# A change to a kernel

A Trainium2 kernel in raw Bass. Each change is traced through the code before it is run; then its result is given, and at the end why.

## The inputs

From the reference program:

~~~python
D_MODEL = 1024
BATCH = 1
SEQ = 256
DEPTH = 1
HEAD_DIM = 64
N_HEADS_MOBA = 8
N_HEADS_SB = 8
MOBA_WIDTH = N_HEADS_MOBA * HEAD_DIM
SB_WIDTH = N_HEADS_SB * HEAD_DIM
N_BRANCHES = 2
IN_WIDTH = 3 * MOBA_WIDTH + 3 * SB_WIDTH + N_BRANCHES * D_MODEL
MOBA_BLOCK = 256
MOBA_TOPK = 3
MOBA_Q_CHUNK = 16
SB_Q_BLOCK = 128
D_FF = 2816
CONV_WIDTH = 3
REL_BUCKETS = 32
REL_MAX_DIST = 128
NORM_EPS = 1e-6
NEG_INF = -1e30
DEPTH_2 = 2
GRID_W = 64
CTX_LEN = 256
EPS = 1e-6
A_WIDTH = D_MODEL // 2
A_CONV_W = 31
B_GROUPS = 4
B_WIDTH = D_MODEL // 2
B_GROUP_DIM = B_WIDTH // B_GROUPS
C_WIDTH = D_MODEL // 2
C_CONV_W = 3
N_Q_HEADS = (D_MODEL // 2) // HEAD_DIM
N_KV_HEADS = max(N_Q_HEADS // 4, 1)
Q_GROUP = N_Q_HEADS // N_KV_HEADS
ATT_WIDTH = N_Q_HEADS * HEAD_DIM
KV_WIDTH = N_KV_HEADS * HEAD_DIM
WINDOW = 128
BLOCK = 128
ROPE_BASE = 10000.0
NEG_INF_2 = -1e30
EVEN_IN = 3 * A_WIDTH + 2 * B_WIDTH
EVEN_MIX = A_WIDTH + B_WIDTH
ODD_MIX = C_WIDTH + ATT_WIDTH
def setup_inputs(seed=0):
    out = dict(first_inputs(seed))
    for name, value in second_inputs(seed + 1).items():
        if name != "x":
            out[name + "_2"] = value
    return out
def setup_inputs(seed=0):
    import zlib
    import numpy as np
    out = dict(_drawn_inputs(seed))
    spreads = {}
    factors = {'b_conv': 4.628,
     'ctx_2': 16.248,
     'c_ctx_2': 7.575,
     'e_norm_2': 8.0,
     'e_b_mod_2': 5.238,
     'e_a_conv_b_2': 8.0,
     'e_a_ln_g_2': 8.0,
     'e_a_ln_b_2': 8.0,
     'e_a_pw_b_2': 8.0,
     'o_norm_2': 7.673,
     'o_b_mod_2': 3.637,
     'o_sink_2': 8.0,
     'final_norm_2': 8.43}
    for name, (base, spread) in spreads.items():
        noise = np.random.default_rng([zlib.crc32(name.encode()), seed]).standard_normal(out[name].shape)
        drawn = base * np.exp(spread * noise) if base else spread * noise
        out[name] = __import__('jax').numpy.asarray(drawn.astype(out[name].dtype))
    for name, factor in factors.items():
        out[name] = (out[name] * factor).astype(out[name].dtype)
    return out
~~~

## The kernel

This version passes the check below. Parts that the changes do not touch are left out, as marked.

~~~python
import numpy as np
from contextlib import ExitStack
import concourse.bass as bass
from concourse import mybir
F32 = mybir.dt.float32
F32R = mybir.dt.float32r
BF16 = mybir.dt.bfloat16
ALU = mybir.AluOpType
ACT = mybir.ActivationFunctionType
AX_X = mybir.AxisListType.X
P = 128
T = 256
D = 1024
KT = D // P
HD = 64
NH = 8
FF_STEPS = 11
CHUNK = 2048
RAW = 4
SPL = 3
EPS = 1e-6
NEG = -1e30
BIG = 3.0e38
QK = 0.125
LIN_QKV, LIN_GATE, LIN_BR, LIN_OUT, LIN_FFN = 0, 12, 20, 24, 28
LIN_EIN = LIN_FFN + 3 * FF_STEPS
LIN_PW = LIN_EIN + 10
LIN_EOUT = LIN_PW + 1
LIN_OIN = LIN_EOUT + 4
LIN_OOUT = LIN_OIN + 13
N_LIN = LIN_OOUT + 4
OIN_PARTS = {u: [(u, 0), (u, 1)] if u < 4 else [(4 + (u - 4) // 2, u % 2)] for u in range(16)}
OIN_CHUNK = {u: parts[-1][0] for u, parts in OIN_PARTS.items() if parts[-1][1] == 1}
MOD_FIRST = 8
N_MOD = 48
LIN_OPEN = 1
ADA_SC_M, ADA_SH_M, ADA_GT_M, ADA_SH_F, ADA_SC_F, ADA_GT_F = 0, 4, 8, 12, 16, 20
E_SC, E_SH, E_GT, O_SC, O_SH, O_GT = 24, 28, 32, 36, 40, 44
CONV_W = 31
CONV_VECTOR = {2: [(0, 0, 13)], 3: [(0, 13, 25)], 4: [(0, 25, 31), (2, 0, 4)], 5: [(2, 4, 16)], 6: [(2, 16, 28)],
               7: [(2, 28, 31), (3, 0, 14)], 8: [(3, 14, 31)]}
CONV_SCALAR = {2: [(1, 0, 7)], 3: [(1, 7, 14)], 4: [(1, 14, 21)], 5: [(1, 21, 28)], 6: [(1, 28, 31), (3, 0, 6)],
               7: [(3, 6, 17)], 8: [(3, 17, 28)], 9: [(3, 28, 31)]}
PRODS = 3
def stream_order():
    order = [("lin", 0)] + [("mod", m) for m in range(MOD_FIRST)]
    m = MOD_FIRST
    for j in range(LIN_BR + 3):
        order += [("lin", j)] if j else []
        n = int(j % 3 == 2) if j < LIN_GATE else 0 if j == LIN_GATE else 2 if j < LIN_BR - 1 else 1
        order += [("mod", m + k) for k in range(n)]
        m += n
    order += [("lin", j) for j in range(LIN_BR + 3, LIN_FFN + 1)]
    order += [("mod", m), ("lin", LIN_FFN + 1)]
    m += 1
    for i in range(FF_STEPS - 1):
        j = LIN_FFN + 2 + 3 * i
        order += [("lin", j), ("lin", j + 1), ("mod", m), ("lin", j + 2)]
        m += 1
    order += [("lin", LIN_EIN - 1)]
    for j in range(LIN_EIN, N_LIN):
        n = int(LIN_EIN + 2 <= j < LIN_EIN + 4 or LIN_EOUT < j < LIN_EOUT + 4 or LIN_OIN + 4 <= j < LIN_OIN + 8)
        order += [("mod", m + k) for k in range(n)]
        m += n
        order += [("lin", j)]
    assert m == N_MOD
    return order
ORDER = stream_order()
RAW_OF_LIN = [0] * N_LIN
RAW_OF_MOD = [0] * N_MOD
for _r, (_kind, _n) in enumerate(ORDER):
    (RAW_OF_LIN if _kind == "lin" else RAW_OF_MOD)[_n] = _r
VEC_SIZES = [("mod_bias", 4 * N_MOD), ("g_mix", 8), ("g_ffn", 8), ("g_final", 8),
# ... lines 74 to 76 left out
VEC = {}
# ... lines 78 to 81 left out
N_VEC = _at
# ... lines 83 to 87 left out
def mod_col(m, t, v):
    return 4 * m + 2 * t + v
def build(nc, xs_d, cond_d, vec_d, rel_d, w_d, fw_d, c0_d, c1_d, c2_d, c3_d, diff_d, out_d):
    ctx = ExitStack()
    with ctx:
        def sb(name, shape, dt=F32):
            return ctx.enter_context(nc.sbuf_tensor(name, shape, dt))
        sems = {}
        def sem(name):
            if name not in sems:
                sems[name] = ctx.enter_context(nc.semaphore(name))
            return sems[name]
# ... lines 100 to 116 left out
        arena = sb("arena", [P, 10496])
        att = sb("att", [P, 7 * 384])
        rstd = sb("rstd", [P, 2 * T])
        bank = [ctx.enter_context(nc.psum_tensor(f"bank{i}", [P, 512], F32)) for i in range(4)]
        wide = ctx.enter_context(nc.psum_tensor("wide", [P, 4, 512], F32))
# ... lines 122 to 129 left out
        TREV = 3
# ... lines 131 to 145 left out
        UW = T + 30
        u_pad = arena[:, 0:4 * 2 * UW].rearrange("p (t s n) -> p t s n", t=4, s=2)
        b_val = arena[:, 2304:4352].rearrange("p (t n) -> p t n", n=512)
        sgate = arena[:, 4352:8448].rearrange("p (t n) -> p t n", n=512)
        conv = arena[:, 8448:10496].rearrange("p (t n) -> p t n", n=512)
        ln_tmp = arena[:, 0:2048].rearrange("p (t n) -> p t n", n=512)
        glu = arena[:, 4352:5376].rearrange("p (t n) -> p t n", n=512)
        y_b = b_val
        four = [att[:, 0:512], att[:, 512:1024]]
        conv_prod = [att[:, 1024 + 512 * n:1536 + 512 * n] for n in range(PRODS)]
        q_raw = arena[:, 0:1024]
        q_rot = arena[:, 1024:2048].rearrange("p (t n) -> p t n", n=T)
        k_all = arena[:, 2048:2560]
        k_raw = arena[:, 2560:2816]
        v_tok = arena[:, 3072:3584].rearrange("p (t n) -> p t n", n=P)
        rot_tmp = arena[:, 3584:4608]
        ccx = arena[:, 4608:4608 + 4 * 258].rearrange("p (t n) -> p t n", n=258)
        cb = arena[:, 5696:6720].rearrange("p (t n) -> p t n", n=T)
        cg_ag = arena[:, 6720:8768].rearrange("p (t n) -> p t n", n=T)
        y_c = arena[:, 0:1024].rearrange("p (t n) -> p t n", n=T)
        c3 = arena[:, 9472:9472 + N_C3]
        rope_cos, rope_sin, swap, band = c3[:, 0:256], c3[:, 256:512], c3[:, 512:640], c3[:, 640:896]
        w_prob = [att[:, 0:512], att[:, 512:1024]]
        w_pt = [att[:, 1024:1536], att[:, 1536:2048]]
        def col(name, i):
            return vec[:, bass.ds(VEC[name] + i, 1)]
        def modc(m, t, v=0):
            return modv[:, mod_col(m, t, v):mod_col(m, t, v) + 1]
        def shift_col(base, k, v=0):
            return modc(base + k // 2, k % 2, v)
        def conv_part(t, k, engine):
            acc, src = conv[:, t, :].rearrange("p (s n) -> p s n", s=2), u_pad[:, t, :, k:k + T]
            if t == 3:
                s = 0 if engine == "vector" else 1
                acc, src = acc[:, s, :], src[:, s, :]
            return acc, src
        def mod_row(base, v):
            return modv[:, 4 * base:4 * base + 16].rearrange("p (k v) -> p k v", v=2)[:, :, v]
        class Steps:
            def __init__(self, eng, name):
                self.eng, self.sem, self.base, self.off = eng, sem(name), 0, 0
            def mark(self, ins):
                self.base += 1
                ins.then_inc(self.sem, 1)
            def value(self):
                return self.off + self.base
            def wait(self):
                self.eng.wait_ge(self.sem, self.value())
            def enter(self, i, per):
                self.off, self.per, self.start = i * per, per, self.base
            def leave(self, count):
                assert self.base - self.start == self.per, (self.base, self.start, self.per)
                self.base = self.start + self.per * count
                self.off = 0
        NORMS = {"mix": (0, 0, 0, (ADA_SH_M, 0), 0), "even_ctx": (1, 1, 24, (E_SH, 1), 24),
# ... lines 201 to 203 left out
        def square_tmp(name):
            return gain_sq if name == "odd_ctx" else norm_tmp
        def squares_before(n):
            return KT * (n + (n > 3))
        block = ctx.enter_context(nc.Block())
        @block.sync
        def _(sp):
            def load(r, slot, freed=None):
                if freed is not None:
                    sp.wait_ge(sem("lo_done" if freed[0] == "lin" else "mod_done"), freed[1] + 1)
                src = w_d[bass.ds(r, 1), :, :].rearrange("a p n -> (a p) n")
                sp.dma_start(raw[:, slot, :], src).then_inc(sem(f"arrived{slot}"), 16)
            for r in range(MOD_FIRST + 4):
                load(r, r % RAW, ORDER[r - RAW] if r >= RAW else None)
# ... lines 218 to 236 left out
        def _(pool):
            pool.memset(zeros[:, :], 0.0).then_inc(sem("zeros_set"), 1)
            for h in range(NH):
                pool.wait_ge(sem("sb_ln"), h + 1)
                pool.wait_ge(sem("sb_relu"), h + 1)
                nc.gpsimd.tensor_tensor(sb_r, sb_r, sb_t, ALU.add).then_inc(sem("sb_sum"), 1)
                pool.wait_ge(sem("sb_sum"), h + 1)
                nc.gpsimd.tensor_tensor(sb_r, sb_r, past, ALU.mult).then_inc(sem("sb_kept"), 1)
            def product(c):
                pool.wait_ge(sem("gelu_done"), c + 1)
                pool.wait_ge(sem("value_conv"), c + 1)
                nc.gpsimd.tensor_tensor(cv, cv, cg, ALU.mult).then_inc(sem("ffn_mult"), 1)
                pool.wait_ge(sem("g_hi_done"), c + 1)
                nc.gpsimd.tensor_tensor(g_lo[:, :, :], cv, g_hi[:, :, :].bitcast(F32), ALU.subtract).then_inc(sem("g_lo_done"), 1)
            product(0)
            with pool.Fori(0, FF_STEPS - 1) as i:
                product(i + 1)
            pool.wait_ge(sem("ffn_down_evac"), 8)
            pool.memset(u_pad[:, :, :, 0:15], 0.0).then_inc(sem("pads_set"), 1)
            pool.memset(u_pad[:, :, :, 15 + T:UW], 0.0).then_inc(sem("pads_set"), 1)
            n = 0
            for t in (1, 3):
                pool.wait_ge(sem("conv_opened"), 1 if t == 1 else 2)
                for k in range(1, CONV_W):
                    acc, _ = conv_part(t, k, "scalar")
                    pool.wait_ge(sem("prod_ready"), n + 1)
                    if n:
                        pool.wait_ge(sem("prod_used"), n)
                    prod = conv_prod[n % PRODS]
                    prod = prod.rearrange("p (s n) -> p s n", s=2) if t == 1 else prod[:, 0:T]
                    nc.gpsimd.tensor_tensor(acc, acc, prod, ALU.add).then_inc(sem("prod_used"), 1)
                    n += 1
            for g in range(4):
                pool.wait_ge(sem("y_b_raw"), g + 1)
                pool.wait_ge(sem("ein_evac"), 10)
                nc.gpsimd.tensor_tensor(y_b[:, g, :], y_b[:, g, :], sgate[:, 4 + g, :], ALU.mult).then_inc(sem("y_b"), 1)
        @block.scalar
        def _(act):
            me = Steps(act, "act_steps")
            act.dma_start(cond_ada, bass.AP(cond_d.tensor, 0, [[0, P], [1, D]])).then_inc(sem("cond_ada_loaded"), 16)
            act.dma_start(rel[0:32, :], rel_d).then_inc(sem("rel_loaded"), 16)
# ... lines 278 to 281 left out
            def split(j, slot=None, rslot=None, arrived=None):
                if isinstance(j, int):
                    if j >= N_LIN:
                        return
                    r = RAW_OF_LIN[j]
                    slot, rslot, arrived = j % SPL, r % RAW, 16 * (r // RAW + 1)
                act.wait_ge(sem(f"arrived{rslot}"), arrived)
                if not isinstance(j, int) or j >= SPL:
                    act.wait_ge(sem("lin_done"), LIN_OPEN + j - (SPL - 1))
                nc.scalar.copy(w_hi[:, slot, :], raw[:, rslot, :]).then_inc(sem("hi_done"), 1)
            preloads = []
            def preload(func):
                preloads.append(func)
                c = 39 + len(preloads)
                me.mark(nc.scalar.activation(small[:, c:c + 1], eps_col, func))
            def squares(name, ready):
                n, s = NORMS[name][:2]
                preload(ACT.Ln)
                for k in range(KT):
                    for sname, v in ready(k):
                        act.wait_ge(sem(sname), v)
                    nc.scalar.activation(square_tmp(name)[:, k, :], xs[:, k, s * T:(s + 1) * T],
                                         ACT.Square).then_inc(sem("squares"), 1)
            def rstd_of(name):
                n, s = NORMS[name][:2]
                act.wait_ge(sem("sumsq"), n + 1)
                out = rstd[:, s * T:(s + 1) * T]
                me.mark(nc.scalar.activation(out, bank[2 + s][:, s * T:(s + 1) * T], ACT.Ln, bias=EPS_AP, scale=1.0 / D))
                me.wait()
                nc.scalar.activation(out, out, ACT.Exp, scale=-0.5).then_inc(sem("rstd_ready"), 1)
            def shift_hi(name):
                n, s, _, (sh, v), before = NORMS[name]
                for k in range(KT):
                    act.wait_ge(sem("normed"), before + k + 1)
                    nc.scalar.activation(h_hi[:, k, s * T:(s + 1) * T], norm_tmp[:, k, :], ACT.Identity,
                                         bias=shift_col(sh, k, v), scale=1.0).then_inc(sem("norm_hi"), 1)
            eps_col = small[:, 63:64]
            eps2_col = small[:, 59:60]
            EPS_AP = eps_col
# ... lines 321 to 328 left out
            def load_trev(h):
                act.dma_start(trev[:, h % TREV, :], bass.AP(diff_d.tensor, 384 * h, [[1, P], [1, T]])
                              ).then_inc(sem(f"trev_loaded{h % TREV}"), 16)
# ... lines 332 to 344 left out
                    act.wait_ge(sem("lin_done"), LIN_OPEN + j + 1)
# ... lines 346 to 350 left out
            for h in range(NH + 1):
# ... lines 352 to 380 left out
                if h:
                    act.wait_ge(sem("sb_min"), h)
                    if h >= 2:
                        act.wait_ge(sem("pv_done"), h - 1)
                    nc.scalar.activation(aw, sb_e, ACT.Exp, scale=QK).then_inc(sem("aw_ready"), 1)
                if h < NH:
                    me.wait()
                    nc.scalar.activation(sb_t, sb_t, ACT.Ln, bias=1.0).then_inc(sem("sb_ln"), 1)
                    if h:
                        act.wait_ge(sem("e_done"), h)
                    nc.scalar.activation(sb_r, wide[:, 2, 0:384], ACT.Relu, scale=QK).then_inc(sem("sb_relu"), 1)
                    split(j + 2)
                if h < NH:
                    act.wait_ge(sem("lin_done"), LIN_OPEN + j + 1)
# ... lines 395 to 422 left out
            def conv_first(which, dst, c):
                for t in range(2):
                    tile = 2 * c + t + (22 if which else 0)
                    nc.scalar.activation(dst[:, t, :], bank[which][:, t * T:(t + 1) * T], ACT.Identity,
                                         bias=col("b_conv", tile), scale=col("w_conv", 88 + tile)).then_inc(sem("tap2"), 1)
            split(LIN_FFN + 2)
            act.wait_ge(sem("lin_done"), LIN_OPEN + LIN_FFN + 1)
            conv_first(0, cv, 0)
            split(LIN_FFN + 3)
            act.wait_ge(sem("lin_done"), LIN_OPEN + LIN_FFN + 2)
# ... lines 433 to 441 left out
                act.wait_ge(sem("lin_done"), LIN_OPEN + j + 1)
# ... lines 443 to 445 left out
                act.wait_ge(sem("lin_done"), LIN_OPEN + j + 2)
# ... lines 447 to 451 left out
                act.wait_ge(sem("lin_done"), LIN_OPEN + j + 3)
# ... lines 453 to 455 left out
            for k in range(KT):
                act.wait_ge(sem("ffn_down_evac"), k + 1)
                nc.scalar.activation(norm_tmp[:, k, :], xs[:, k, 0:T], ACT.Square).then_inc(sem("squares"), 1)
                nc.scalar.activation(gain_sq[:, k, :], xs[:, k, 0:T], ACT.Square,
                                     scale=col("g_final", k)).then_inc(sem("squares"), 1)
            act.wait_ge(sem("sumsq"), 4)
            nc.scalar.activation(rstd[:, 0:T], bank[2][:, 0:T], ACT.Ln, bias=EPS_AP,
                                 scale=1.0 / D).then_inc(sem("sumsq_read"), 1)
            act.wait_ge(sem("both_sums"), 1)
            me.mark(nc.scalar.activation(rstd2, rstd2, ACT.Ln, bias=eps2_col, scale=1.0 / D))
            me.wait()
            me.mark(nc.scalar.activation(rstd2, rstd2, ACT.Exp, scale=-0.5))
            nc.scalar.activation(rstd[:, 0:T], rstd[:, 0:T], ACT.Exp, scale=-0.5).then_inc(sem("rstd_ready"), 1)
            shift_hi("even_x")
            shift_hi("even_ctx")
# ... lines 471 to 473 left out
            def chunk_banks(i):
                b = 2 * (i % 2)
                return wide[:, b:b + 2, :]
            def fourier_evac(g):
                for s in range(2):
                    act.wait_ge(sem("four_a"), 2 * g + s + 1)
                    if g:
                        act.wait_ge(sem("four_b"), g)
                    nc.scalar.copy(four[s], bank[2 * s][:, :]).then_inc(sem("four_ready"), 1)
            def fourier_out(g):
                act.wait_ge(sem("four_b"), g + 1)
                nc.scalar.copy(y_b[:, g, :], bank[1][:, :]).then_inc(sem("y_b_raw"), 1)
            n_prod = 0
            for i in range(10):
                split(LIN_EIN + i + 2)
                for t, k0, k1 in CONV_SCALAR.get(i, ()):
                    act.wait_ge(sem("glu_done"), 1 if t == 1 else 2)
                    act.wait_ge(sem("pads_set"), 2)
                    for k in range(k0, k1):
                        acc, src = conv_part(t, k, "scalar")
                        if k == 0:
                            nc.scalar.activation(acc, src, ACT.Identity, bias=col("a_conv_b", t),
                                                 scale=col("a_conv_w", t)).then_inc(sem("conv_opened"), 1)
                            continue
                        if n_prod >= PRODS:
                            act.wait_ge(sem("prod_used"), n_prod - PRODS + 1)
                        prod = conv_prod[n_prod % PRODS]
                        prod = prod.rearrange("p (s n) -> p s n", s=2) if t == 1 else prod[:, 0:T]
                        nc.scalar.activation(prod, src, ACT.Copy,
                                             scale=col("a_conv_w", 4 * k + t)).then_inc(sem("prod_ready"), 1)
                        n_prod += 1
                act.wait_ge(sem("lin_done"), LIN_OPEN + LIN_EIN + i + 1)
                src = chunk_banks(i)
                if i < 4 and i % 2 == 0:
                    ins = nc.scalar.copy(u_pad[:, i:i + 2, :, 15:15 + T], src.rearrange("p t (s n) -> p t s n", s=2))
                elif i < 4:
                    if i == 3:
                        act.wait_ge(sem("glu_done"), 1)
                    ins = nc.scalar.activation(glu, src, ACT.Sigmoid)
                elif i < 6:
                    ins = nc.scalar.copy(b_val[:, 2 * (i - 4):2 * (i - 4) + 2, :], src)
                else:
                    t = 2 * (i - 6)
                    ins = nc.scalar.activation(sgate[:, t:t + 2, :], src, ACT.Silu)
                ins.then_inc(sem("ein_evac"), 1)
                if i >= 7:
                    fourier_out(i - 7)
                if i >= 6:
                    fourier_evac(i - 6)
            fourier_out(3)
            preload(ACT.Ln)
            for t in range(4):
                act.wait_ge(sem("centered"), t + 1)
                nc.scalar.activation(ln_tmp[:, t, :], conv[:, t, :], ACT.Square).then_inc(sem("ln_squares"), 1)
            act.wait_ge(sem("ln_sumsq"), 1)
            me.mark(nc.scalar.activation(rstd[:, :], bank[3][:, :], ACT.Ln, bias=EPS_AP, scale=1.0 / 512))
            me.wait()
            nc.scalar.activation(rstd[:, :], rstd[:, :], ACT.Exp, scale=-0.5).then_inc(sem("ln_rstd"), 1)
            preload(ACT.Silu)
            silu_at = []
            for t in range(5):
# ... lines 535 to 539 left out
                if t:
                    act.wait_ge(me.sem, silu_at[t - 1])
                    nc.scalar.copy(h_hi[:, t - 1, :], conv[:, t - 1, :]).then_inc(sem("u_hi"), 1)
            split(LIN_PW + 2)
            for t in range(4):
                act.wait_ge(sem("y_a"), t + 1)
                nc.scalar.copy(h_hi[:, 4 + t, :], ln_tmp[:, t, :]).then_inc(sem("y_hi"), 1)
            act.wait_ge(sem("lin_done"), LIN_OPEN + LIN_PW + 1)
# ... lines 548 to 563 left out
                act.wait_ge(sem("lin_done"), LIN_OPEN + j + 1)
# ... lines 565 to 570 left out
            def window_pt(u):
                act.wait_ge(sem("wt_done"), u + 1)
                if u >= 2:
                    act.wait_ge(sem("wpv_done"), u - 1)
                nc.scalar.copy(w_pt[u % 2], bank[2 + u % 2][:, :]).then_inc(sem("wpt_ready"), 1)
            for u in range(18):
# ... lines 577 to 579 left out
                if u < 16:
# ... lines 581 to 587 left out
                    nc.scalar.activation(small[:, 33 + 2 * (u % 2):34 + 2 * (u % 2)], nb, ACT.Exp, scale=1.0,
                                         bias=col("sink", t + 4 * b)).then_inc(sem("wexp"), 1)
                if c is not None:
                    act.wait_ge(sem("lin_done"), LIN_OPEN + LIN_OIN + 3 + c + 1)
                    src = wide[:, c % 2, :].rearrange("p (t n) -> p t n", n=T)
                    if c < 4 and c % 2 == 0:
                        nc.scalar.copy(ccx[:, c:c + 2, 1:1 + T], src).then_inc(sem("oin_evac"), 1)
                    elif c in (4, 5):
                        nc.scalar.copy(cb[:, 2 * c - 8:2 * c - 6, :], src).then_inc(sem("oin_evac"), 1)
                    elif c >= 6:
                        nc.scalar.copy(cg_ag[:, 2 * (c - 6):2 * (c - 6) + 2, :], src).then_inc(sem("oin_evac"), 1)
                if 1 <= u < 17:
                    window_pt(u - 1)
# ... lines 601 to 613 left out
        def _(dve):
# ... lines 615 to 623 left out
                    dve.wait_ge(sem("lin_done"), LIN_OPEN + j - (SPL - 1))
# ... lines 625 to 635 left out
            def mods_before(j):
                r, mods = RAW_OF_LIN[j] - 1, []
                while r > MOD_FIRST and ORDER[r][0] == "mod":
                    mods.insert(0, ORDER[r][1])
                    r -= 1
                return mods
            def mod_static(m, j):
                r = RAW_OF_MOD[m]
                mod(m, r % RAW, 16 * (r // RAW + 1), j, j % SPL)
            def split(j, slot=None, rslot=None, mod_before=None, done=0):
                if isinstance(j, int):
                    if j >= N_LIN:
                        return
                    slot, rslot = j % SPL, RAW_OF_LIN[j] % RAW
                if isinstance(j, int):
                    for mod_before in mods_before(j)[done:]:
                        mod_static(mod_before, j)
                    mod_before = (mods_before(j) or [None])[-1]
                if mod_before is not None:
                    dve.wait_ge(sem("mod_done"), mod_before + 1)
                dve.wait_ge(sem("hi_done"), j + 1)
                nc.vector.tensor_tensor(w_lo[:, slot, :], raw[:, rslot, :], w_hi[:, slot, :].bitcast(F32),
                                        ALU.subtract).then_inc(sem("lo_done"), 1)
            def coefficients(at, gain, scale_cols):
                nc.vector.scalar_tensor_tensor(coef[:, at:at + 8], scale_cols, 1.0, vec[:, VEC[gain]:VEC[gain] + 8],
                                               ALU.add, ALU.mult).then_inc(sem("coef_ready"), 1)
            batches = []
            def mod_bias(m0, m1):
                one = m0 < E_SC or m0 >= O_GT
                dve.wait_ge(sem("mod_done"), m1)
                a, b = 4 * m0, 4 * m1
                dst, bias = modv[:, a:b], vec[:, VEC["mod_bias"] + a:VEC["mod_bias"] + b]
                if one:
                    dst, bias = (z.rearrange("p (c v) -> p c v", v=2)[:, :, 0] for z in (dst, bias))
                nc.vector.tensor_tensor(dst, dst, bias, ALU.add).then_inc(sem("mod_biased"), 1)
                batches.append(m1)
                dve.wait_ge(sem("mod_biased"), len(batches))
            def norm(name, coefs_before, rstd_of=None):
                n, s, at, (sh, v), before = NORMS[name]
                if rstd_of is None:
                    rstd_of = rstd[:, s * T:(s + 1) * T]
                dve.wait_ge(sem("rstd_ready"), n + 1)
                dve.wait_ge(sem("coef_ready"), coefs_before)
                for k in range(KT + 2):
                    if k < KT:
                        nc.vector.scalar_tensor_tensor(norm_tmp[:, k, :], xs[:, k, s * T:(s + 1) * T],
                                                       coef[:, at + k:at + k + 1], rstd_of,
                                                       ALU.mult, ALU.mult).then_inc(sem("normed"), 1)
                    if k >= 2:
                        dve.wait_ge(sem("norm_hi"), before + k - 1)
                        nc.vector.scalar_tensor_tensor(h_lo[:, k - 2, s * T:(s + 1) * T], norm_tmp[:, k - 2, :],
                                                       shift_col(sh, k - 2, v),
                                                       h_hi[:, k - 2, s * T:(s + 1) * T].bitcast(F32),
                                                       ALU.add, ALU.subtract).then_inc(sem("norm_lo"), 1)
            nc.vector.memset(rel[32:33, :], 1.0).then_inc(sem("rel_one"), 1)
            nc.vector.memset(small[:, 59:60], EPS * EPS).then_inc(sem("eps_set"), 1)
# ... lines 692 to 747 left out
            for i in range(4):
                split(LIN_BR + i + 2)
                n, two = i // 2, i % 2
                dve.wait_ge(sem("lin_done"), LIN_OPEN + LIN_BR + i + 1)
# ... lines 752 to 756 left out
                if not two:
                    nc.vector.tensor_tensor(m, src, g, ALU.mult).then_inc(sem("br_evac"), 1)
                else:
                    if n:
                        dve.wait_ge(sem("mixed"), n)
                    nc.vector.tensor_tensor(mix2, src, g, ALU.mult).then_inc(sem("br_evac"), 1)
                    dve.wait_ge(sem("br_evac"), i + 1)
                    nc.vector.tensor_tensor(m, m, mix2, ALU.add).then_inc(sem("mixed"), 1)
                    dve.wait_ge(sem("mixed_hi"), n + 1)
                    nc.vector.tensor_tensor(h_lo[:, 4 * n:4 * n + 4, 0:T], m.rearrange("p (k n) -> p k n", n=T),
                                            h_hi[:, 4 * n:4 * n + 4, 0:T].bitcast(F32),
                                            ALU.subtract).then_inc(sem("mixed_lo"), 1)
            for i in range(4):
                split(LIN_OUT + i + 2)
                dve.wait_ge(sem("lin_done"), LIN_OPEN + LIN_OUT + i + 1)
                for t in range(2):
                    k = 2 * i + t
                    nc.vector.scalar_tensor_tensor(xs[:, k, 0:T], bank[i % 2][:, t * T:(t + 1) * T], shift_col(ADA_GT_M, k),
                                                   xs[:, k, 0:T], ALU.mult, ALU.add).then_inc(sem("out_evac"), 1)
            norm("ffn", 2)
            def conv_taps(which, dst, c):
# ... lines 778 to 783 left out
                for t in range(2):
# ... lines 785 to 787 left out
                    if t == 0:
                        me.mark(ins)
                ins.then_inc(sem("gate_conv" if which else "value_conv"), 1)
            split(LIN_FFN + 2)
            conv_taps(0, cv, 0)
# ... lines 793 to 813 left out
            for k in range(KT):
# ... lines 815 to 818 left out
                        dve.wait_ge(sem("lin_done"), LIN_OPEN + LIN_EIN)
                nc.vector.scalar_tensor_tensor(xs[:, k, 0:T], wide[:, k // 2, (k % 2) * T:(k % 2 + 1) * T],
                                               shift_col(ADA_GT_F, k), xs[:, k, 0:T], ALU.mult,
                                               ALU.add).then_inc(sem("ffn_down_evac"), 1)
            dve.wait_ge(sem("sumsq"), 4)
            me.mark(nc.vector.tensor_copy(rstd2, bank[3][:, 0:T]))
            me.wait()
            dve.wait_ge(sem("sumsq_read"), 1)
            nc.vector.scalar_tensor_tensor(rstd2, bank[2][:, 0:T], EPS, rstd2, ALU.mult, ALU.add).then_inc(sem("both_sums"), 1)
            norm("even_x", 5, rstd_of=rstd2)
            norm("even_ctx", 5)
            taps = 0
            for i in range(10):
                split(LIN_EIN + i + 2)
                if i == 0:
                    for k in range(KT):
                        nc.vector.scalar_tensor_tensor(xs[:, k, 0:T], xs[:, k, 0:T], col("g_final", k), rstd[:, 0:T],
                                                       ALU.mult, ALU.mult).then_inc(sem("final_scaled"), 1)
                if i in (2, 4):
                    dve.wait_ge(sem("ein_evac"), i)
                    dst = u_pad[:, i - 2:i, :, 15:15 + T]
                    nc.vector.tensor_tensor(dst, dst, glu.rearrange("p t (s n) -> p t s n", s=2),
                                            ALU.mult).then_inc(sem("glu_done"), 1)
                for t, k0, k1 in CONV_VECTOR.get(i, ()):
                    dve.wait_ge(sem("glu_done"), 1 if t == 0 else 2)
                    dve.wait_ge(sem("pads_set"), 2)
                    for k in range(k0, k1):
                        acc, src = conv_part(t, k, "vector")
                        if k == 0:
                            ins = nc.vector.tensor_scalar(acc, src, col("a_conv_w", t), col("a_conv_b", t), ALU.mult, ALU.add)
                        else:
                            dve.wait_ge(sem("conv_tap"), taps)
                            ins = nc.vector.scalar_tensor_tensor(acc, src, col("a_conv_w", 4 * k + t), acc, ALU.mult, ALU.add)
                        ins.then_inc(sem("conv_tap"), 1)
                        taps += 1
            dve.wait_ge(sem("ln_sum"), 1)
            for t in range(4):
                nc.vector.scalar_tensor_tensor(conv[:, t, :], bank[2][:, :], -1.0 / 512, conv[:, t, :],
                                               ALU.mult, ALU.add).then_inc(sem("centered"), 1)
            dve.wait_ge(sem("ln_rstd"), 1)
            for t in range(6):
                if t < 4:
                    nc.vector.tensor_tensor(conv[:, t, :], conv[:, t, :], rstd[:, :], ALU.mult).then_inc(sem("ln_scaled"), 1)
                if t >= 2:
                    dve.wait_ge(sem("u_hi"), t - 1)
                    nc.vector.tensor_tensor(h_lo[:, t - 2, :], conv[:, t - 2, :], h_hi[:, t - 2, :].bitcast(F32),
                                            ALU.subtract).then_inc(sem("u_lo"), 1)
            for t in range(4):
# ... lines 867 to 869 left out
                    dve.wait_ge(sem("lin_done"), LIN_OPEN + LIN_PW + 1)
                nc.vector.scalar_tensor_tensor(ln_tmp[:, t, :], wide[:, t, :], col("pw_b", t), sgate[:, t, :],
                                               ALU.add, ALU.mult).then_inc(sem("y_a"), 1)
                dve.wait_ge(sem("y_hi"), t + 1)
                nc.vector.tensor_tensor(h_lo[:, 4 + t, :], ln_tmp[:, t, :], h_hi[:, 4 + t, :].bitcast(F32),
# ... lines 875 to 880 left out
            for i in range(4):
                split(LIN_EOUT + i + 2)
                dve.wait_ge(sem("lin_done"), LIN_OPEN + LIN_EOUT + i + 1)
                for t in range(2):
                    for s in range(2):
# ... lines 886 to 889 left out
                        nc.vector.scalar_tensor_tensor(xs[:, k, c], wide[:, 2 * (i % 2) + t, c], shift_col(E_GT, k, s),
                                                       xs[:, k, c], ALU.mult, ALU.add).then_inc(sem("eout_evac"), 1)
            mod_bias(36, 44)
            coefficients(32, "o_norm", mod_row(O_SC, 0))
# ... lines 894 to 909 left out
            me.wait()
            nc.vector.tensor_tensor(q_rot.rearrange("p t n -> p (t n)"), q_raw, rot_tmp, ALU.add).then_inc(sem("roped"), 1)
            me.mark(nc.vector.tensor_tensor(k_raw, k_raw, rope_cos, ALU.mult))
            dve.wait_ge(sem("roped"), 1)
            me.mark(nc.vector.tensor_tensor(rot_tmp[:, 0:T], bank[2][:, 0:T], rope_sin, ALU.mult))
            me.wait()
            nc.vector.tensor_tensor(k_all[:, 0:T], k_raw, rot_tmp[:, 0:T], ALU.add).then_inc(sem("roped"), 1)
            for u in range(16):
                c = OIN_CHUNK.get(u)
# ... lines 919 to 927 left out
                    dve.wait_ge(sem("lin_done"), LIN_OPEN + LIN_OIN + 3 + c + 1)
# ... lines 929 to 965 left out
            for i in range(4):
                split(LIN_OOUT + i + 2)
                dve.wait_ge(sem("lin_done"), LIN_OPEN + LIN_OOUT + i + 1)
                for t in range(2):
                    k = 2 * i + t
                    nc.vector.scalar_tensor_tensor(xs[:, k, 0:T], bank[i % 2][:, t * T:(t + 1) * T], shift_col(O_GT, k),
                                                   xs[:, k, 0:T], ALU.mult, ALU.add).then_inc(sem("oout_evac"), 1)
            dve.wait_ge(sem("rstd_ready"), 7)
            for k in range(KT):
# ... lines 975 to 977 left out
        def _(pe):
            mm = nc.tensor.matmul
            ident, ones = c0[:, 0:P], c0[:, P:2 * P]
            def triple(out, w, x, start, stop, skip=False):
                for n, (a, b) in enumerate(((0, 0), (0, 1), (1, 0))):
                    last = mm(out, w[a], x[b], start=start and n == 0, stop=stop and n == 2, skip_group_check=skip)
                return last
            def whl(slot, a, n):
                return w_hi[:, slot, a:a + n], w_lo[:, slot, a:a + n]
            def hhl(k, a, n):
                return h_hi[:, k, a:a + n], h_lo[:, k, a:a + n]
            def features(j, slot, outs, a, n, order=None, ready=None):
                pe.wait_ge(sem("lo_done"), j + 1)
                order = order or [(k, k) for k in range(KT)]
                for m in range(2):
                    for i, (k, hk) in enumerate(order):
                        if ready and m == 0:
                            ready(hk)
                        last = triple(outs[m], whl(slot, 256 * k + P * m, P), hhl(hk, a, n), i == 0, i == KT - 1)
                last.then_inc(sem("lin_done"), 1)
            def tokens(j, slot, outs, a):
                pe.wait_ge(sem("lo_done"), j + 1)
                for m in range(2):
                    for k in range(KT):
                        last = triple(outs[m], hhl(k, a + P * m, P), whl(slot, 256 * k, 256), k == 0, k == KT - 1)
                last.then_inc(sem("lin_done"), 1)
            def halves(b):
                return b[:, 0:T], b[:, T:2 * T]
            def sum_squares(name):
                n, s = NORMS[name][:2]
                if n and s == 0:
                    pe.wait_ge(sem("rstd_ready"), n)
                for k in range(KT):
                    pe.wait_ge(sem("squares"), squares_before(n) + k + 1)
                    last = mm(bank[2 + s][:, s * T:(s + 1) * T], ones, square_tmp(name)[:, k, :], start=(k == 0), stop=(k == KT - 1))
                    if n == 0 and k == 0:
                        last.then_inc(sem("lin_done"), LIN_OPEN)
                last.then_inc(sem("sumsq"), 1)
            def tile_ready(name):
                return lambda k: pe.wait_ge(sem("norm_lo"), NORMS[name][4] + k + 1)
# ... lines 1018 to 1022 left out
            def qkv_step(i, n):
                j = 6 * i + n
                if not isinstance(i, int) or j >= 2:
                    pe.wait_ge(sem("proj_evac"), j - 1)
                if n < 4:
                    features(j, n % SPL, halves(bank[n % 2]), 0, T, ready=tile_ready("mix") if j == 0 else None)
                else:
                    tokens(j, n % SPL, halves(bank[n % 2]), 0)
# ... lines 1031 to 1033 left out
            def q_of(h, branch, a, b):
                t, p0 = h // 2, HD * (h % 2)
                return proj[p0:p0 + HD, 6 * branch + t // 2, (t % 2) * T + a:(t % 2) * T + b]
            def k_of(h, branch, a, b):
                t, p0 = h // 2, HD * (h % 2)
                return proj[p0:p0 + HD, 6 * branch + 2 + t // 2, (t % 2) * T + a:(t % 2) * T + b]
            def v_of(h, branch, m):
                return proj[:, 6 * branch + 4 + h // 4, m * T + (h % 4) * HD:m * T + (h % 4 + 1) * HD]
            def weighted_values(h):
                pe.wait_ge(sem("pt_ready"), h + 1)
                pe.wait_ge(sem("aw_ready"), h + 1)
                if h >= 2 and h % 2 == 0:
                    pe.wait_ge(sem("att_lo"), h // 2)
                p0 = HD * (h % 2)
                for branch, w in ((0, pt[h % 2]), (1, aw)):
                    c = branch * T
                    mm(wide[p0:p0 + HD, 3, c:c + T], v_of(h, branch, 0), w[:, 0:T], start=True, stop=False)
                    last = mm(wide[p0:p0 + HD, 3, c + P:c + T], v_of(h, branch, 1), w[:, T:T + P], start=False, stop=True)
                last.then_inc(sem("pv_done"), 1)
            pe.wait_ge(sem("proj_evac"), 12)
            pe.wait_ge(sem("c1_loaded"), 16)
            def transposed_probs(h):
                pe.wait_ge(sem("prob_ready"), h + 1)
                if h:
                    pe.wait_ge(sem("pt_ready"), h)
                nc.tensor.transpose(wide[:, 1, 0:128], prob[:, 0:128], ident)
                nc.tensor.transpose(wide[:, 1, 128:256], prob[:, 128:256], ident)
                nc.tensor.transpose(wide[:, 1, 256:384], prob[:, 256:384], ident).then_inc(sem("pt_done"), 1)
            def stick_exponents(h):
                pe.wait_ge(sem("sb_kept"), h + 1)
                if h:
                    pe.wait_ge(sem("sb_min"), h)
                e = bank[2]
                mm(e[:, 0:256], k_of(h, 1, 0, 128), q_of(h, 1, 0, 256), start=True, stop=False)
                mm(e[:, 0:256], tri8, sb_r[:, 0:256], start=False, stop=False)
                mm(e[:, 128:256], all8, sb_r[:, 256:384], start=False, stop=True)
                mm(e[:, 256:384], k_of(h, 1, 128, 256), q_of(h, 1, 128, 256), start=True, stop=False)
                mm(e[:, 256:384], tri8, sb_r[:, 256:384], start=False, stop=True).then_inc(sem("e_done"), 1)
# ... lines 1072 to 1107 left out
                last.then_inc(sem("lin_done"), 1)
# ... lines 1109 to 1119 left out
            def down(j, slot, c):
                pe.wait_ge(sem("lo_done"), j + 1)
                pe.wait_ge(sem("g_lo_done"), c + 1)
                for k in range(2):
                    for m in range(KT):
                        last = triple(wide[:, m // 2, (m % 2) * T:(m % 2 + 1) * T], whl(slot, 1024 * k + P * m, P),
                                      (g_hi[:, k, :], g_lo[:, k, :]), False, True, skip=True)
                last.then_inc(sem("lin_done"), 1)
# ... lines 1128 to 1154 left out
            def fourier_a(g):
                if g:
                    pe.wait_ge(sem("four_ready"), 2 * g)
                else:
                    pe.wait_ge(sem("fold_ready"), 2)
                    pe.wait_ge(sem("ein_evac"), 6)
                for s in range(2):
                    for lt in range(2):
                        last = mm(bank[2 * s][:, lt * T:(lt + 1) * T], b_val[:, g, s * T + lt * P:s * T + (lt + 1) * P],
                                  fold[:, g, :, :].rearrange("p c n -> p (c n)"), start=True, stop=True)
                    last.then_inc(sem("four_a"), 1)
            def fourier_b(g):
                pe.wait_ge(sem("four_ready"), 2 * g + 2)
                if g:
                    pe.wait_ge(sem("y_b_raw"), g)
                for s in range(2):
                    for q, (part, table) in enumerate(((0, cos_l), (1, sin_l))):
                        for lt in range(2):
                            last = mm(bank[1][:, s * T:(s + 1) * T], four[s][:, lt * T + part * P:lt * T + (part + 1) * P],
                                      table[:, lt, :], start=(q == 0 and lt == 0), stop=(q == 1 and lt == 1))
                last.then_inc(sem("four_b"), 1)
# ... lines 1176 to 1179 left out
                    pe.wait_ge(sem("ein_evac"), i - 1)
# ... lines 1181 to 1189 left out
                                last = triple(wide[:, m, s * T:(s + 1) * T], whl(j % SPL, 256 * k + P * m, P),
                                              hhl(k, s * T, T), k == 0, k == KT - 1)
                    last.then_inc(sem("lin_done"), 1)
                if i >= 7:
                    fourier_b(i - 7)
                if i >= 6:
                    fourier_a(i - 6)
            fourier_b(3)
            pe.wait_ge(sem("four_ready"), 8)
            for n, t in enumerate((0, 2, 1, 3)):
                if t != 1:
                    pe.wait_ge(sem("conv_tap"), CONV_W * {0: 1, 2: 2, 3: 3}[t])
                if t in (1, 3):
                    pe.wait_ge(sem("prod_used"), (CONV_W - 1) * (1 if t == 1 else 2))
                last = mm(bank[2][:, :], ones, conv[:, t, :], start=(n == 0), stop=(n == 3))
            last.then_inc(sem("ln_sum"), 1)
            for t in range(4):
                pe.wait_ge(sem("ln_squares"), t + 1)
                last = mm(bank[3][:, :], ones, ln_tmp[:, t, :], start=(t == 0), stop=(t == 3))
            last.then_inc(sem("ln_sumsq"), 1)
            pe.wait_ge(sem("lo_done"), LIN_PW + 1)
            pe.wait_ge(sem("ein_evac"), 10)
            for m in range(4):
                for k in range(4):
# ... lines 1214 to 1240 left out
            last.then_inc(sem("lin_done"), 1)
# ... lines 1242 to 1261 left out
                    last.then_inc(sem("lin_done"), 1)
# ... lines 1263 to 1266 left out
            def unit(u):
                return (u // 2) % 4, u // 8, u % 2
# ... lines 1269 to 1329 left out
    scale = 1.0 / np.sqrt(T * P)
# ... lines 1331 to 1348 left out
def k8(w):
    n = w.shape[1] // 256
    return list(w.reshape(8, P, n, 256).transpose(2, 1, 0, 3).reshape(n, P, CHUNK))
def transposed(w):
    n = w.shape[1] // 256
    return list(w.T.reshape(n, 2, P, 1024).transpose(0, 2, 1, 3).reshape(n, P, CHUNK))
def k4(w):
    n = w.shape[1] // 512
    return list(w.reshape(4, P, n, 512).transpose(2, 1, 0, 3).reshape(n, P, CHUNK))
def k2(w):
    n = w.shape[0] // 256
    return list(w.reshape(n, 2, P, 1024).transpose(0, 2, 1, 3).reshape(n, P, CHUNK))
def tiles(v):
    return v.reshape(-1, P).T
def rows(m):
    return np.concatenate([tiles(r) for r in m], 1)
def kernel(**inputs):
# ... lines 1366 to 1410 left out
    bias = [ba[D:2 * D], ba[:D], ba[2 * D:3 * D], ba[3 * D:4 * D], ba[4 * D:5 * D], ba[5 * D:]]
    for b in (a["e_b_mod_2"][0], a["o_b_mod_2"][0]):
        bias += [b[D:2 * D], b[:D], b[2 * D:]]
    bias = np.repeat(tiles(np.concatenate(bias)), 2, axis=1)
# ... lines 1415 to 1427 left out
    aps = [nc.dram_tensor("in_" + k, v.shape, F32, kind="ExternalInput").ap() for k, v in arrays.items()]
    diff = nc.dram_tensor("diff", (8, 384), F32).ap()
    out = nc.dram_tensor("out", (P, KT, T), F32, kind="ExternalOutput").ap()
# ... lines 1431 to 1434 left out
~~~

## The check

Each version is built for the chip and then run in the instruction-level simulator with its race detector on. The run must end, and the outputs must be finite and agree with the reference within bounds. A version can fail by a data race, a semaphore race, a deadlock, NaN or inf, wrong values, a read of memory that it has not written, or a refusal by the build. The simulator fills memory that was never written with NaN and refuses most reads of bytes that still belong to an earlier tile.

## Change 1, to the kernel above

~~~diff
--- before.py
+++ after.py
@@ -37,11 +37,8 @@
 ADA_SC_M, ADA_SH_M, ADA_GT_M, ADA_SH_F, ADA_SC_F, ADA_GT_F = 0, 4, 8, 12, 16, 20
 E_SC, E_SH, E_GT, O_SC, O_SH, O_GT = 24, 28, 32, 36, 40, 44
 CONV_W = 31
-CONV_VECTOR = {2: [(0, 0, 13)], 3: [(0, 13, 25)], 4: [(0, 25, 31), (2, 0, 4)], 5: [(2, 4, 16)], 6: [(2, 16, 28)],
-               7: [(2, 28, 31), (3, 0, 14)], 8: [(3, 14, 31)]}
-CONV_SCALAR = {2: [(1, 0, 7)], 3: [(1, 7, 14)], 4: [(1, 14, 21)], 5: [(1, 21, 28)], 6: [(1, 28, 31), (3, 0, 6)],
-               7: [(3, 6, 17)], 8: [(3, 17, 28)], 9: [(3, 28, 31)]}
-PRODS = 3
+CONV_TAPS = [(t + d, k) for t in (0, 2) for k in range(CONV_W) for d in range(2)]
+CONV_AFTER = {2: (0, 11), 3: (11, 22), 4: (22, 32), 5: (32, 43), 6: (43, 54), 7: (54, 65), 8: (65, 76), 9: (76, 124)}
 def stream_order():
     order = [("lin", 0)] + [("mod", m) for m in range(MOD_FIRST)]
     m = MOD_FIRST
@@ -152,7 +149,6 @@
         glu = arena[:, 4352:5376].rearrange("p (t n) -> p t n", n=512)
         y_b = b_val
         four = [att[:, 0:512], att[:, 512:1024]]
-        conv_prod = [att[:, 1024 + 512 * n:1536 + 512 * n] for n in range(PRODS)]
         q_raw = arena[:, 0:1024]
         q_rot = arena[:, 1024:2048].rearrange("p (t n) -> p t n", n=T)
         k_all = arena[:, 2048:2560]
@@ -173,12 +169,8 @@
             return modv[:, mod_col(m, t, v):mod_col(m, t, v) + 1]
         def shift_col(base, k, v=0):
             return modc(base + k // 2, k % 2, v)
-        def conv_part(t, k, engine):
-            acc, src = conv[:, t, :].rearrange("p (s n) -> p s n", s=2), u_pad[:, t, :, k:k + T]
-            if t == 3:
-                s = 0 if engine == "vector" else 1
-                acc, src = acc[:, s, :], src[:, s, :]
-            return acc, src
+        def conv_part(t, k):
+            return conv[:, t, :].rearrange("p (s n) -> p s n", s=2), u_pad[:, t, :, k:k + T]
         def mod_row(base, v):
             return modv[:, 4 * base:4 * base + 16].rearrange("p (k v) -> p k v", v=2)[:, :, v]
         class Steps:
@@ -254,18 +246,6 @@
             pool.wait_ge(sem("ffn_down_evac"), 8)
             pool.memset(u_pad[:, :, :, 0:15], 0.0).then_inc(sem("pads_set"), 1)
             pool.memset(u_pad[:, :, :, 15 + T:UW], 0.0).then_inc(sem("pads_set"), 1)
-            n = 0
-            for t in (1, 3):
-                pool.wait_ge(sem("conv_opened"), 1 if t == 1 else 2)
-                for k in range(1, CONV_W):
-                    acc, _ = conv_part(t, k, "scalar")
-                    pool.wait_ge(sem("prod_ready"), n + 1)
-                    if n:
-                        pool.wait_ge(sem("prod_used"), n)
-                    prod = conv_prod[n % PRODS]
-                    prod = prod.rearrange("p (s n) -> p s n", s=2) if t == 1 else prod[:, 0:T]
-                    nc.gpsimd.tensor_tensor(acc, acc, prod, ALU.add).then_inc(sem("prod_used"), 1)
-                    n += 1
             for g in range(4):
                 pool.wait_ge(sem("y_b_raw"), g + 1)
                 pool.wait_ge(sem("ein_evac"), 10)
@@ -483,25 +463,8 @@
             def fourier_out(g):
                 act.wait_ge(sem("four_b"), g + 1)
                 nc.scalar.copy(y_b[:, g, :], bank[1][:, :]).then_inc(sem("y_b_raw"), 1)
-            n_prod = 0
             for i in range(10):
                 split(LIN_EIN + i + 2)
-                for t, k0, k1 in CONV_SCALAR.get(i, ()):
-                    act.wait_ge(sem("glu_done"), 1 if t == 1 else 2)
-                    act.wait_ge(sem("pads_set"), 2)
-                    for k in range(k0, k1):
-                        acc, src = conv_part(t, k, "scalar")
-                        if k == 0:
-                            nc.scalar.activation(acc, src, ACT.Identity, bias=col("a_conv_b", t),
-                                                 scale=col("a_conv_w", t)).then_inc(sem("conv_opened"), 1)
-                            continue
-                        if n_prod >= PRODS:
-                            act.wait_ge(sem("prod_used"), n_prod - PRODS + 1)
-                        prod = conv_prod[n_prod % PRODS]
-                        prod = prod.rearrange("p (s n) -> p s n", s=2) if t == 1 else prod[:, 0:T]
-                        nc.scalar.activation(prod, src, ACT.Copy,
-                                             scale=col("a_conv_w", 4 * k + t)).then_inc(sem("prod_ready"), 1)
-                        n_prod += 1
                 act.wait_ge(sem("lin_done"), LIN_OPEN + LIN_EIN + i + 1)
                 src = chunk_banks(i)
                 if i < 4 and i % 2 == 0:
@@ -514,6 +477,8 @@
                     ins = nc.scalar.copy(b_val[:, 2 * (i - 4):2 * (i - 4) + 2, :], src)
                 else:
                     t = 2 * (i - 6)
+                    if i == 6:
+                        act.wait_ge(sem("glu_done"), 2)
                     ins = nc.scalar.activation(sgate[:, t:t + 2, :], src, ACT.Silu)
                 ins.then_inc(sem("ein_evac"), 1)
                 if i >= 7:
@@ -827,7 +792,6 @@
             nc.vector.scalar_tensor_tensor(rstd2, bank[2][:, 0:T], EPS, rstd2, ALU.mult, ALU.add).then_inc(sem("both_sums"), 1)
             norm("even_x", 5, rstd_of=rstd2)
             norm("even_ctx", 5)
-            taps = 0
             for i in range(10):
                 split(LIN_EIN + i + 2)
                 if i == 0:
@@ -839,18 +803,17 @@
                     dst = u_pad[:, i - 2:i, :, 15:15 + T]
                     nc.vector.tensor_tensor(dst, dst, glu.rearrange("p t (s n) -> p t s n", s=2),
                                             ALU.mult).then_inc(sem("glu_done"), 1)
-                for t, k0, k1 in CONV_VECTOR.get(i, ()):
-                    dve.wait_ge(sem("glu_done"), 1 if t == 0 else 2)
+                for n in range(*CONV_AFTER.get(i, (0, 0))):
+                    t, k = CONV_TAPS[n]
+                    dve.wait_ge(sem("glu_done"), 1 if t < 2 else 2)
                     dve.wait_ge(sem("pads_set"), 2)
-                    for k in range(k0, k1):
-                        acc, src = conv_part(t, k, "vector")
-                        if k == 0:
-                            ins = nc.vector.tensor_scalar(acc, src, col("a_conv_w", t), col("a_conv_b", t), ALU.mult, ALU.add)
-                        else:
-                            dve.wait_ge(sem("conv_tap"), taps)
-                            ins = nc.vector.scalar_tensor_tensor(acc, src, col("a_conv_w", 4 * k + t), acc, ALU.mult, ALU.add)
-                        ins.then_inc(sem("conv_tap"), 1)
-                        taps += 1
+                    acc, src = conv_part(t, k)
+                    if k == 0:
+                        ins = nc.vector.tensor_scalar(acc, src, col("a_conv_w", t), col("a_conv_b", t), ALU.mult, ALU.add)
+                    else:
+                        dve.wait_ge(sem("conv_tap"), n - 1)
+                        ins = nc.vector.scalar_tensor_tensor(acc, src, col("a_conv_w", 4 * k + t), acc, ALU.mult, ALU.add)
+                    ins.then_inc(sem("conv_tap"), 1)
             dve.wait_ge(sem("ln_sum"), 1)
             for t in range(4):
                 nc.vector.scalar_tensor_tensor(conv[:, t, :], bank[2][:, :], -1.0 / 512, conv[:, t, :],
@@ -1196,12 +1159,9 @@
                     fourier_a(i - 6)
             fourier_b(3)
             pe.wait_ge(sem("four_ready"), 8)
-            for n, t in enumerate((0, 2, 1, 3)):
-                if t != 1:
-                    pe.wait_ge(sem("conv_tap"), CONV_W * {0: 1, 2: 2, 3: 3}[t])
-                if t in (1, 3):
-                    pe.wait_ge(sem("prod_used"), (CONV_W - 1) * (1 if t == 1 else 2))
-                last = mm(bank[2][:, :], ones, conv[:, t, :], start=(n == 0), stop=(n == 3))
+            for t in range(4):
+                pe.wait_ge(sem("conv_tap"), 2 * CONV_W * (t // 2 + 1) + t % 2 - 1)
+                last = mm(bank[2][:, :], ones, conv[:, t, :], start=(t == 0), stop=(t == 3))
             last.then_inc(sem("ln_sum"), 1)
             for t in range(4):
                 pe.wait_ge(sem("ln_squares"), t + 1)
~~~

### Trace

1. The hunks, in order.
- Constants: `CONV_VECTOR`, `CONV_SCALAR` and `PRODS` go; `CONV_TAPS` and `CONV_AFTER` come.
- Buffers: `conv_prod` (att columns 1024 to 2560) goes.
- `conv_part` loses `engine` and the half split of tile 3.
- Pool: the add loop over tiles 1 and 3 goes, with its waits on `conv_opened`, `prod_ready` and `prod_used`.
- Scalar: the product loop goes, with its waits on `glu_done`, `pads_set` and `prod_used`; a wait `glu_done` >= 2 is added at i == 6 before the write of `sgate`.
- Vector: all 124 taps run here, with `conv_tap` waits of `n - 1`.
- TensorE: the `ln_sum` loop goes in order 0 to 3, with new `conv_tap` counts.

2. Tap table. `(t + d, k) for t in (0, 2) for k ... for d` gives 2 x 31 x 2 = 124 entries. For tiles 0 and 1, n = 2k + d; for tiles 2 and 3, n = 62 + 2k + d. The `CONV_AFTER` ranges abut: 0, 11, 22, 32, 43, 54, 65, 76, 124. Every tap is issued once, in order. Does any tap lose its opener? n = 0, 1, 62 and 63 have k = 0 and write `acc` without reading it, so each tile is opened before it is accumulated.

3. Read-after-write between taps. Tap n >= 2 of a pair reads the `acc` that tap n - 2 wrote. `dve.wait_ge(sem("conv_tap"), n - 1)` needs n - 1 increments, those of taps 0 to n - 2. Tap 2 waits for 1, which is tap 0 done. Tap 64 (tile 2, k = 1) waits for 63: taps 0 to 62. Tap 123 waits for 122: taps 0 to 121, and 121 is tile 3 with k = 29. Could tap n - 1 supply the count before tap n - 2? The Trainium skill's page on PSUM states that the VectorE queue is strict FIFO, and all increments of `conv_tap` come from this one queue, so the count names a prefix. Tap n - 1 may still be in flight, but it writes the other tile. The explicit wait is one of the cures that the skill's VectorE page gives for a same-engine read-after-write.

4. Sources of the taps. `u_pad` interiors come from the scalar copy, then the `glu` product on Vector. At i = 2 the product of tiles 0 and 1 precedes the taps, and `glu_done` >= 1 is waited. Taps 62 and up fall in i = 7 (54 to 65), wait `glu_done` >= 2, and that increment is issued at i = 4. Pads: `pads_set` >= 2 is waited by each tap. Source columns are `k:k + T`, at most 30 + 256 = 286 = `UW`, so they stay inside a row.

5. `glu` against `sgate`. Both begin at arena 4352, and `glu` covers `sgate[0:2]`, 4352 to 5376. The removed scalar loop waited `glu_done` >= 2 at i = 6, before the Silu, so does the Silu write now race the Vector read of `glu`? The added line `if i == 6: act.wait_ge(sem("glu_done"), 2)` stands right before that write. At i = 3 the `glu_done` >= 1 wait remains. Chunks 7 to 9 write from 5376 upward, past `glu`.

6. Other orderings that the removed scalar waits carried. `pads_set` was waited by ACT at i = 2. ACT later overwrites pads and interiors through `ln_tmp` (arena 0 to 2048, over `u_pad` 0 to 2288). Is that still ordered after the Pool memsets and all tap reads? The Square waits `centered`, which Vector issues after `ln_sum`, which TensorE issues after `conv_tap` 124; each tap waited `pads_set`. The chain covers both the memsets and the last read. The earlier arena users raise no new matter for chunks 0 and 1, which ACT wrote without that wait before. For chunk 4 onward, `lin_done` of those chunks follows `norm_lo`, hence the FFN evacuation and with it the products that Pool made.

7. `conv` region. Tiles 1 and 3 are now written by Vector after the same `pads_set` and `glu_done` waits that ACT had. The `pads_set` memsets follow `ffn_down_evac` >= 8. `c3` overlaps `conv[2]` and `conv[3]`; its load is in left-out lines that the diff does not alter. The conv tiles are last read by the Vector `u_lo` subtraction, as before.

8. TensorE counts. `2 * CONV_W * (t // 2 + 1) + t % 2 - 1` gives 61, 62, 123, 124. The last tap of tile 0 is n = 60, so 61 increments cover it; tile 1 ends at 61 (62), tile 2 at 122 (123), tile 3 at 123 (124). The matmuls use start at t == 0 and stop at t == 3 over `bank[2]`, one 512-column bank. `four_ready` >= 8 still precedes them, so ACT has read the Fourier data out of `bank[2]`. `centered` waits `ln_sum`, so the in-place writes follow all reads.

9. Pool after removal. It now reaches the `y_b` loop early. Each g waits `y_b_raw` >= g + 1 and `ein_evac` >= 10, so the gate tiles `sgate[4 + g]` are written. Could it overwrite `b_val[g]` under the Fourier matmul? `y_b_raw` g + 1 follows `four_b` g + 1, which follows `four_ready` and `four_a` for that g, so the matmul reads are over.

10. Deadlock. Is there a cycle at the new ACT wait? `glu_done` 2 comes from Vector at i = 4, which needs `ein_evac` 4 and `hi_done` for LIN_EIN + 6. ACT issues both, at i = 3 and i = 4, ahead of i = 6. Long tap runs at i = 9 wait only on Vector's own `conv_tap` and on counts already met. `split(LIN_EIN + 10)` at i = 8 precedes them, so `lo_done` for LIN_PW is supplied before TensorE asks. TensorE reaches `ln_sum` without needing anything later from Vector. The loop closes.

11. Values and legality. `acc` and `src` are both [128, 2, 256]; the weights use column `4 * k + t` and the bias column t, the indices the scalar version used. Tile 3 now covers both halves in one tap. All SBUF inputs start at partition 0, so no quadrant mismatch arises. `conv_part` has a single printed caller with two arguments, and `conv_prod` has no remaining printed user.

12. Weighing. No count, overlap or chain came out short. The riskiest access is the Silu write of `sgate[0:2]` over `glu`, closed by the added `act.wait_ge(sem("glu_done"), 2)`; next is the interleaved accumulation, closed by the `n - 1` wait. The forecast is a pass, with more time spent on Vector at i = 9.

Verdict before the run: it passes the check (chance of passing: 93 in 100).

### Result

The version passed the check. It also gave the right result on a Trainium2 chip.

## Why change 1 passed

A near version failed with a data race:

~~~text
RaceCondition: Single-core race (core 0)
WRITE(arena) without proper synchronization with prior op READ(arena) which is DVE instruction #466, but this WRITE is only synchronized with DVE instructions through #465.
Prior Instruction I-2276 : DVE TensorTensor wait:S[ein_evac]>=4 out=[dt.float32@arena_set+1159:[[10496, 128], [286, 4], [1, 256]]] in=[dt.float32@arena_set+1159:[[10496, 128], [286, 4], [1, 256]], dt.float32@arena_set+4352:[[10496, 128], [1, 1024]]] op=AluOpType.mult  update:S[glu_done]++1
[cut]
~~~

From that version to this one:

~~~diff
--- before.py
+++ after.py
@@ -478,4 +478,6 @@
                 else:
                     t = 2 * (i - 6)
+                    if i == 6:
+                        act.wait_ge(sem("glu_done"), 2)
                     ins = nc.scalar.activation(sgate[:, t:t + 2, :], src, ACT.Silu)
                 ins.then_inc(sem("ein_evac"), 1)
~~~

The weak spot is `glu`, which shares arena 4352 to 5376 with `sgate[0:2]`. Vector's second `glu` product reads it at i = 4, and ACT's Silu at i = 6 overwrites it. In the earlier passing kernel ACT's `CONV_SCALAR` loop gave the order: its i = 6 entry `(3, 0, 6)` waited `glu_done` >= 2 before the Silu. Change 1 removes that loop and puts `act.wait_ge(sem("glu_done"), 2)` directly before the write.

The near version lacks only that wait. Its message names the read: DVE #466, a TensorTensor on `ein_evac` >= 4 that reads 1024 columns at 4352 and increments `glu_done`. The racing WRITE(arena) is not printed; it is likely the Silu at i = 6.

The phrase "through #465" fits the code. Chunk 6's `lin_done` needs `lo_done` for LIN_EIN + 6, which Vector's `split` issues at i = 4 just before that product. So the remaining chain likely stops one instruction short. The deciding rule, from the message and the code, is that a write needs a wait that covers another engine's last read of the same bytes.

The interleaved taps hold by the `n - 1` wait, and TensorE's counts 61, 62, 123 and 124 match the last tap of each tile. The passing version is reported right on the chip; the near version's chip behaviour is not run.

The trace in hindsight. The forecast was right. Step 5 decided it: it asked whether the removed ACT wait left Silu racing the read of `glu`, and closed it with the added line, the one whose absence gave the race. Recounting the tap ranges, the `n - 1` waits, the `conv_tap` counts and the arena offsets finds one harmless slip: step 4 puts taps 62 and up in i = 7, but only taps 62 to 64 run there; taps 65 to 123 run at i = 8 and i = 9, behind the same `glu_done` >= 2 wait. Step 6 names chunks 0 and 1 and chunk 4 onward only, but its `norm_lo` chain serves chunks 2 and 3 as well. Step 7 left the load of `c3` to lines not printed and said so. The result settles its doubts over deadlock and the pad order for the simulator run.

To carry over. When work moves off an engine, list the waits that leave with its loop and check each later write by that engine into aliased bytes; a chain through a neighbouring instruction, here the `split` just before the read, can stop one short.
